# A change to a kernel

A Trainium2 kernel in Tile for eight cores. Each change is traced through the code before it is run; then its result is given, and at the end why.

## The inputs

From the reference program:

~~~python
D_MODEL = 1024
BATCH = 1
SEQ = 1024
DEPTH = 1
CHUNK = 64
DN_HEADS = 4
DN_DK = 128
DN_DV = 128
DN_CONV = 4
SG_GROUPS = 4
SG_GROUP_DIM = 128
SG_BLOCK = 128
FFN_DIM = 2816
FFN_CONV = 3
LN_EPS = 1e-5
RMS_EPS = 1e-6
L2_EPS = 1e-6
DEEPNORM_ALPHA = (2 * DEPTH) ** 0.25
DEEPNORM_BETA = (8 * DEPTH) ** -0.25
QK_W = DN_HEADS * DN_DK
V_W = DN_HEADS * DN_DV
SG_W = SG_GROUPS * SG_GROUP_DIM
IN_SPLIT_SIZES = (2 * QK_W + V_W, V_W, DN_HEADS, DN_HEADS, 2 * SG_W, 2 * D_MODEL)
IN_COLS = sum(IN_SPLIT_SIZES)
kernel_name = "hybrid_deltanet_spatialgate_convffn_deepnorm"
_first_inputs = setup_float32
_narrow_inputs = setup_float32
~~~

The reference program's inputs, by name, type and shape, before any split over the cores:

~~~text
x: bfloat16 [1, 1024, 1024]
w_in: bfloat16 [1, 1024, 5128]
conv_qkv: bfloat16 [1, 4, 1536]
a_log: bfloat16 [1, 4]
dt_bias: bfloat16 [1, 4]
dn_norm_w: bfloat16 [1, 128]
w_branch_a: bfloat16 [1, 512, 1024]
sg_ln_g: bfloat16 [1, 512]
sg_ln_b: bfloat16 [1, 512]
w_spatial: bfloat16 [1, 4, 128, 128]
b_spatial: bfloat16 [1, 4, 128]
w_branch_b: bfloat16 [1, 512, 1024]
w_out: bfloat16 [1, 1024, 1024]
ln1_g: bfloat16 [1, 1024]
ln1_b: bfloat16 [1, 1024]
w_up: bfloat16 [1, 1024, 5632]
conv_ffn: bfloat16 [1, 3, 5632]
w_down: bfloat16 [1, 2816, 1024]
ln2_g: bfloat16 [1, 1024]
ln2_b: bfloat16 [1, 1024]
~~~

## The kernel

This version passes the check below. Parts that the changes do not touch are left out, as marked.

~~~python
import numpy as np
import ml_dtypes
import concourse.bass as bass
from concourse import mybir
from concourse.libnrt import PhysicalAddress, logical_to_physical_core_id, get_dma_mask_from_physical
BF = mybir.dt.bfloat16
F32 = mybir.dt.float32
ACT = mybir.ActivationFunctionType
OP = mybir.AluOpType
POOL = mybir.EngineType.Pool
SP = mybir.EngineType.SP
ALPHA = 2.0 ** 0.25
FT = 11
# ... lines 14 to 26 left out
def route(arm, r):
    phys = logical_to_physical_core_id(arm.logical - arm.logical % 8 + r)
    return PhysicalAddress.from_phys(phys), get_dma_mask_from_physical(int(arm) % 128, phys)
def lanes(arm, src, dst):
    base = arm.logical - arm.logical % 8
    a = logical_to_physical_core_id(base + src)
    b = logical_to_physical_core_id(base + dst)
    return bin(get_dma_mask_from_physical(a, b)).count("1")
# ... lines 35 to 47 left out
def kernel(tc, ins, outs):
    nc = tc.nc
    sp, act, dve, pool, pe = nc.sync, nc.scalar, nc.vector, nc.gpsimd, nc.tensor
# ... lines 51 to 53 left out
    pid = sp.partition_id()
# ... lines 55 to 68 left out
    with ExitStack() as es:
        cst = es.enter_context(tc.sbuf_pool(name="cst", bufs=1))
        def T(shape, dt, name):
            return cst.tile(shape, dt, name=name)
        x_own = T([128, 2, 1024], BF, "x_own")
# ... lines 74 to 84 left out
        wo_r = T([128, 2, 1024], BF, "wo_r")
        hal_r = T([128, 16], BF, "hal_r")
        dn_r = T([128, 2, 1024], BF, "dn_r")
# ... lines 88 to 91 left out
        ident = cb[:, 0:128]
# ... lines 93 to 97 left out
        wk = ph1.enter_context(tc.sbuf_pool(name="w1", bufs=3))
        pmm = ph1.enter_context(tc.psum_pool(name="pmm", bufs=2))
        pdn = ph1.enter_context(tc.psum_pool(name="pdn", bufs=4))
        ptr = ph1.enter_context(tc.psum_pool(name="ptr", bufs=2))
# ... lines 102 to 104 left out
        pend = []
        def fill(n):
            for _ in range(n):
                if queue:
                    queue.pop(0)()
        def flush():
            while pend:
                pend.pop(0)()
        def MM():
            flush()
            return pmm.tile([128, 512], F32, name="mm")
        def DN():
            return pdn.tile([128, 512], F32, name="dn")
        def TR():
            return ptr.tile([128, 1024], BF, name="tr")
        def blk(t, it):
            return t[:, it, :]
        def pb(t, it):
            return t[:, it * 128:(it + 1) * 128]
# ... lines 124 to 126 left out
        def flat(t):
            return t[:].rearrange("p a b -> p (a b)")
# ... lines 129 to 131 left out
        sp.dma_start(out=x_own[:, 0, :], in_=xv[:, 0, :])
        sp.dma_start(out=x_own[:, 1, :], in_=xv[:, 1, :])
# ... lines 134 to 142 left out
        def wload(off, n, at, splits=1):
            t = at.rearrange("p (a n) -> p a n", a=8)
            src = w_in[:, bass.ds(off, n)].rearrange("(a p) c -> p a c", p=128)
            for i in range(splits):
                a0, a1 = 8 * i // splits, 8 * (i + 1) // splits
# ... lines 148 to 150 left out
        w_v = wload(sp.snap(1024 + p256), 256, arena2[:, 4096:6144])
        w_q = wload(p256, 256, arena2[:, 2048:4096])
        w_z = wload(sp.snap(1536 + p256), 256, arena2[:, 6144:8192])
        nw = T([128, 128], BF, "nw")
        sp.dma_start(out=nw[:], in_=ins["dn_norm_w"][0].partition_broadcast(128))
        w_vs = wload(sp.snap(2568 + p256), 256, arena2[:, 8192:10240])
        w_u = wload(sp.snap(2056 + p256), 256, arena2[:, 10240:12288])
        wsp = T([128, 2, 128], BF, "wsp")
        sp.dma_start(out=wsp[:], in_=ins["w_spatial"][0].rearrange("g p q -> p g q"))
        bsp = T([1, 256], BF, "bsp")
        sp.dma_start(out=bsp[:], in_=ins["b_spatial"].rearrange("o g p -> o (g p)"))
        sgg = T([128, 256], BF, "sgg")
        sgb = T([128, 256], BF, "sgb")
        sp.dma_start(out=sgg[:], in_=ins["sg_ln_g"][0].partition_broadcast(128))
        sp.dma_start(out=sgb[:], in_=ins["sg_ln_b"][0].partition_broadcast(128))
        w_gb = wload(sp.snap(4104 + p512), 512, arena[:, 4096:8192], 2)
        w_ga = wload(sp.snap(3080 + p512), 512, arena[:, 0:4096], 2)
        wa = arena[:, 8192:10240].rearrange("p (a c) -> p a c", a=4)
        wb = arena[:, 10240:12288].rearrange("p (a c) -> p a c", a=4)
        for t, nm in ((wb, "w_branch_b"), (wa, "w_branch_a")):
            src = ins[nm][0]
            sp.dma_start(out=t[:, 0:2, :], in_=src[bass.ds(p256, 256), :].rearrange("(a p) c -> p a c", p=128))
            sp.dma_start(out=t[:, 2:4, :], in_=src[bass.ds(q256, 256), :].rearrange("(a p) c -> p a c", p=128))
        wo = T([128, 4, 1024], BF, "wo")
        lnp = T([128, 4, 1024], BF, "lnp")
        cf_raw = T([66, 128], BF, "cf_raw")
        gb_raw = T([16, 128], BF, "gb_raw")
        def late_loads():
            for i in range(2):
                sp.dma_start(out=wo[:, 2 * i:2 * i + 2, :], in_=ins["w_out"][0].rearrange("(a p) c -> p a c", p=128)[:, 2 * i:2 * i + 2, :])
            for i, nm in enumerate(("ln1_g", "ln1_b")):
                sp.dma_start(out=gb_raw[8 * i:8 * i + 8, :], in_=ins[nm][0].rearrange("(a c) -> a c", c=128))
            for i in range(2):
                sp.dma_start(out=cf_raw[33 * i:33 * i + 33, :], in_=ins["conv_ffn"][0][:, bass.ds(sp.snap(2816 * i + p1408), 1408)].rearrange("j (a c) -> j a c", c=128))
# ... lines 185 to 196 stand in the diff
        pool.memset(nhalf[:], -0.5)
        pool.memset(hal_r[:], 0.0)
        pool.memset(ab_r[:], 0.0)
        for i in range(3):
# ... lines 201 to 207 stand in the diff
            for arm in tc.SwitchCoreId([POOL], n=128):
                pa, mask = route(arm, arm.logical % 8 ^ 1)
                cc.remote_dma(dst, src, remote_sem=sem, pid=pa.pnc, routing_id=pa.rid, dma_engine_mask=mask)
                n = bin(mask).count("1")
            cc.wait_inc(sem, n, acquire=[dst])
        hpF = T1([128, 4], F32, "hpF")
# ... lines 214 to 223 left out
        for j in range(2):
            tr = TR()
            for kt in range(8):
                pe.transpose(tr[:, kt * 128:(kt + 1) * 128], x_own[:, j, kt * 128:(kt + 1) * 128], ident)
            trv = tr[:].rearrange("p (a t) -> p a t", a=8)
            dve.tensor_copy(xT[:, 0:4, 3 + j * 128:131 + j * 128], trv[:, 0:4, :])
            dve.tensor_copy(xT[:, 4:8, 3 + j * 128:131 + j * 128], trv[:, 4:8, :])
        warm2 = DN()
        for i in range(14):
            pe.matmul(warm2[:, 0:128], lhsT=onesB[:], rhs=onesB[:], start=True, stop=True)
        dve.tensor_scalar(out=xh[:], in0=x_halo[:], scalar1=hmask[:, 0:1], scalar2=None, op0=OP.mult)
# ... lines 235 to 248 stand in the diff
            return [lambda ps, kt=kt: pe.matmul(ps[:, 0:width], lhsT=w[:, kt, n * 128:(n + 1) * 128], rhs=xT[:, kt, lo:lo + width], start=kt == 0, stop=kt == 7) for kt in range(8)]
        def mm_tm(w, c):
            return [lambda ps, kt=kt: pe.matmul(ps[:, 0:256], lhsT=xT[:, kt, 3 + c * 128:131 + c * 128], rhs=w[:, kt, :], start=kt == 0, stop=kt == 7) for kt in range(8)]
        cw = T1([128, 3, 2, 4], BF, "cw")
        dgw = T1([128, 3, 8, 128], BF, "dgw")
        kT = T1([128, 2, 256], BF, "kT")
        qT = T1([128, 2, 256], BF, "qT")
        vT = T1([128, 2, 256], BF, "vT")
        raws = {(sg, h): T1([128, 259], BF, f"raw{sg}{h}") for sg in range(3) for h in range(2)}
        def diag(seg, eng):
            eng.tensor_tensor(out=dgw[:, seg, :, :], in0=ident.unsqueeze(1).to_broadcast([128, 8, 128]), in1=cw[:, seg, :, :].rearrange("p h j -> p (h j)").unsqueeze(2).to_broadcast([128, 8, 128]), op=OP.mult)
        def proj_group(seg, w, h):
            group(mm_cm(w, h, 0, 259), lambda ps: act.copy(raws[seg, h][:], ps[:, 0:259]))
        def conv_mms(seg, hs=(0, 1)):
            return [lambda ps, h=h, j=j: pe.matmul(ps[:, h * 256:(h + 1) * 256], lhsT=dgw[:, seg, h * 4 + j, :], rhs=raws[seg, h][:, j:j + 256], start=j == 0, stop=j == 3) for h in hs for j in range(4)]
        def silu2(ps, dst, hs=(0, 1)):
            for h in hs:
                th = wk.tile([128, 256], BF, name="th")
                act.activation(out=th[:], in_=ps[:, h * 256:(h + 1) * 256], func=ACT.Tanh, scale=0.5)
                dve.scalar_tensor_tensor(out=dst[:, h, :], in0=th[:], scalar=1.0, in1=ps[:, h * 256:(h + 1) * 256], op0=OP.add, op1=OP.mult)
        proj_group(1, w_k, 0)
        fill(8)
        psb = DN()
        for c in range(2):
            for kt in range(8):
                pe.matmul(psb[:, c * 4:c * 4 + 4], lhsT=xT[:, kt, 3 + c * 128:131 + c * 128], rhs=w_ba[:, kt, :, :].rearrange("p a b -> p (a b)"), start=kt == 0, stop=kt == 7)
# ... lines 275 to 277 left out
        dve.tensor_tensor(out=Y[:, :, 2:4], in0=psbv[:, :, 2:4], in1=hpF[:, 0:2].unsqueeze(1).to_broadcast([128, 2, 2]), op=OP.add)
# ... lines 279 to 281 left out
        tr = TR()
# ... lines 283 to 348 left out
        V, Tm = [None, None], [None, None]
# ... lines 350 to 352 left out
        def cv(ap):
            return ap.rearrange("p (a b) -> p a b", a=2)
        trt = TR()
        for c in range(2):
# ... lines 357 to 359 left out
            V[c] = wk.tile([128, 2, 128], BF, name=f"V{c}")
# ... lines 361 to 363 left out
            Tm[c] = wk.tile([128, 2, 128], BF, name=f"Tm{c}")
# ... lines 365 to 382 left out
        glI = T1([128, 4, 128], F32, "glI")
        kbg = T1([128, 4, 128], BF, "kbg")
        kd = T1([128, 4, 128], BF, "kd")
# ... lines 386 to 390 left out
        def small_exps():
# ... lines 392 to 395 left out
            act.activation(out=eq[:], in_=G[:, 0:4], func=ACT.Exp, scale=-1.0)
            act.activation(out=gl[:], in_=G[:, 4:8], func=ACT.Exp, scale=-1.0)
            act.activation(out=bet[:], in_=sb, func=ACT.Exp, scale=-1.0)
        nwh = T1([128, 128], BF, "nwh")
        pool.tensor_scalar(out=nwh[:], in0=nw[:], scalar1=0.5, scalar2=None, op0=OP.mult)
        def z_evac(c):
            def f(ps):
                th = wk.tile([128, 256], BF, name="zt")
                act.activation(out=th[:], in_=ps[:, 0:256], func=ACT.Tanh, scale=0.5)
                zs = wk.tile([128, 256], BF, name="zs")
                dve.scalar_tensor_tensor(out=zs[:], in0=th[:], scalar=1.0, in1=ps[:, 0:256], op0=OP.add, op1=OP.mult)
                for h in range(2):
                    pool.tensor_tensor(out=zg[:, c, h, :], in0=zs[:, h * 128:(h + 1) * 128], in1=nwh[:], op=OP.mult)
# ... lines 409 to 413 left out
        def vs_evac(c):
            def f(ps):
                act.activation(out=vs[:, c, :], in_=ps[:, 0:256], func=ACT.Gelu_apprx_tanh)
                dve.bn_stats(out=bst[:, c, :], in_=vs[:, c, :])
                dve.bn_aggr(out=st[:, c, :], in_=bst[:, c, :])
                if c == 1:
                    xchg(st_r[:], st[:].rearrange("p c f -> p (c f)"), sems[1])
            return f
        def u_evac(gI):
            def f(ps):
                act.activation(out=uT[:, gI, :], in_=ps[:, 0:256], func=ACT.Gelu_apprx_tanh)
            return f
        ta = T1([128, 4, 256], BF, "ta")
        tb = T1([128, 4, 256], BF, "tb")
        def gate_evac(dst, n):
# ... lines 429 to 438 stand in the diff
        for gI in range(2):
            group(mm_cm(w_u, gI), u_evac(gI))
        for n in range(4):
            group(mm_cm(w_gb, n), gate_evac(tb, n))
# ... lines 443 to 474 stand in the diff
        def k_scaled():
            trk[0] = TR()
            for it in range(4):
                pe.transpose(pb(trk[0], it), chs(kT, it), ident)
            dve.tensor_tensor(out=kds[:], in0=e2[:], in1=r2[:], op=OP.mult)
            for it in range(4):
                act.activation(out=blk(kbg, it), in_=pb(trk[0], it), func=ACT.Copy, scale=e1[:, it:it + 1])
            for it in range(4):
                dve.tensor_scalar(out=blk(kd, it), in0=pb(trk[0], it), scalar1=kds[:, it:it + 1], scalar2=None, op0=OP.mult)
            pool.tensor_tensor(out=rin[:, 0:4], in0=sse[:, 0:4], in1=phalf[:, 0:4], op=OP.pow)
            pool.tensor_tensor(out=vsc[:], in0=rin[:, 0:4], in1=bet[:], op=OP.mult)
            pool.tensor_scalar(out=vsc[:], in0=vsc[:], scalar1=0.5, scalar2=None, op0=OP.mult)
# ... lines 487 to 492 stand in the diff
            for it in range(4):
                dve.tensor_scalar(out=blk(vb, it), in0=pb(trk[1], it), scalar1=vsc[:, it:it + 1], scalar2=None, op0=OP.mult)
        f3 = lambda: fill(3)
        nop = lambda: None
        inv_level(1, (f3, f3, small_exps))
        inv_level(2, (f3, f3, k_scaled))
        inv_level(3, (f3, f3, nop))
        inv_level(4, (f3, f3, nop))
# ... lines 501 to 543 stand in the diff
                pa, mask = route(arm, t)
                cc.remote_dma(ab_r[:, r // 2, :, :], ab_s[:], remote_sem=sems[0], pid=pa.pnc, routing_id=pa.rid, dma_engine_mask=mask)
        for arm in tc.SwitchCoreId([POOL], n=128):
# ... lines 547 to 553 stand in the diff
        for it in range(4):
            dve.scalar_tensor_tensor(out=blk(AqT, it), in0=pb(pq, it), scalar=r2[:, it:it + 1], in1=blk(D[1], it), op0=OP.mult, op1=OP.mult)
        pe_ = DN()
        pe.matmul(pe_[:], lhsT=onesB[:], rhs=flat(eqd), start=True, stop=True)
        sqq = wk.tile([128, 2, 256], BF, name="sq")
        dve.tensor_tensor(out=sqq[:], in0=qT[:], in1=qT[:], op=OP.mult)
        for c in range(2):
            dve.tensor_tensor(out=cs(qE, c), in0=qT[:, :, c * 128:(c + 1) * 128], in1=cv(pe_[:, c * 256:c * 256 + 256]), op=OP.mult)
        ss = DN()
        for it in range(4):
            pe.matmul(ss[:, it:it + 1], lhsT=chs(sqq, it), rhs=onesB[:, 0:1], start=True, stop=True)
        dve.tensor_scalar(out=sse[:, 4:8], in0=ss[:, 0:4], scalar1=4e-6, scalar2=None, op0=OP.add)
        fill(4)
        flush()
        pq = DN()
        for it in range(4):
            pe.matmul(pb(pq, it), lhsT=blk(W, it), rhs=blk(AqT, it), start=True, stop=True)
        QT = T1([128, 4, 128], BF, "QT")
        OU = T1([128, 4, 128], BF, "OU")
        dve.tensor_tensor(out=flat(QT), in0=flat(qE), in1=pq[:], op=OP.subtract)
        fill(6)
        po, pq = DN(), DN()
        for it in range(4):
            pe.matmul(pb(po, it), lhsT=blk(AqT, it), rhs=blk(U, it), start=True, stop=it < 2)
            if it >= 2:
                pe.matmul(pb(po, it), lhsT=blk(QT, it), rhs=blk(B0, it - 2), start=False, stop=True)
        for h in range(2):
            pe.matmul(pb(pq, h), lhsT=blk(A0, h), rhs=blk(QT, 2 + h), start=True, stop=True)
        QA = T1([128, 2, 128], BF, "QA")
        dve.tensor_copy(flat(QA), pq[:, 0:256])
        act.copy(flat(OU), po[:])
        ssq = T1([128, 4], F32, "ssq")
        pool.tensor_scalar(out=ssq[:], in0=sse[:, 4:8], scalar1=128.0 * 1e-6, scalar2=None, op0=OP.mult)
        flush()
        sgT = T1([128, 2, 128], BF, "sgT")
        vn = T1([128, 2, 256], BF, "vn")
        obT = T([128, 2, 256], BF, "obT")
        def sg_norm():
            tr = TR()
            for gI in range(2):
                pe.transpose(pb(tr, gI), wsp[:, gI, :], ident)
            dve.tensor_tensor(out=sgT[:], in0=tr[:, 0:256].rearrange("p (a b) -> p a b", a=2), in1=triB.unsqueeze(1).to_broadcast([128, 2, 128]), op=OP.mult)
            stv, strv = st[:], st_r[:].rearrange("p (c f) -> p c f", c=2)
            sm = wk.tile([128, 2, 2], F32, name="sm")
            dve.tensor_tensor(out=sm[:], in0=stv, in1=strv, op=OP.add)
            df = wk.tile([128, 2], F32, name="df")
            dve.tensor_tensor(out=df[:], in0=stv[:, :, 0], in1=strv[:, :, 0], op=OP.subtract)
            dq = wk.tile([128, 2], F32, name="dq")
            dve.scalar_tensor_tensor(out=dq[:], in0=df[:], scalar=0.25, in1=df[:], op0=OP.mult, op1=OP.mult)
            var = wk.tile([128, 2], F32, name="var")
            dve.scalar_tensor_tensor(out=var[:], in0=sm[:, :, 1], scalar=0.5, in1=dq[:], op0=OP.mult, op1=OP.add)
            mu = wk.tile([128, 2], F32, name="mu")
            dve.tensor_scalar(out=mu[:], in0=sm[:, :, 0], scalar1=0.5, scalar2=None, op0=OP.mult)
            ve = wk.tile([128, 2], F32, name="ve")
            pool.tensor_scalar(out=ve[:], in0=var[:], scalar1=1e-5, scalar2=None, op0=OP.add)
            rs = wk.tile([128, 2], F32, name="rs")
            pool.tensor_tensor(out=rs[:], in0=ve[:], in1=nhalf[:, 0:2], op=OP.pow)
            for c in range(2):
                dve.tensor_scalar(out=vn[:, c, :], in0=vs[:, c, :], scalar1=mu[:, c:c + 1], scalar2=rs[:, c:c + 1], op0=OP.subtract, op1=OP.mult)
            dve.tensor_tensor(out=vn[:], in0=vn[:], in1=sgg[:].unsqueeze(1).to_broadcast([128, 2, 256]), op=OP.mult)
            dve.tensor_tensor(out=vn[:], in0=vn[:], in1=sgb[:].unsqueeze(1).to_broadcast([128, 2, 256]), op=OP.add)
        def sg_mix():
            for gI in range(2):
                ps = MM()
                for c in range(2):
                    pe.matmul(pb(ps, c), lhsT=vn[:, c, gI * 128:(gI + 1) * 128], rhs=sgT[:, gI, :], start=True, stop=False)
# ... lines 620 to 628 stand in the diff
            for h in range(2):
                pe.matmul(pb(ps, h), lhsT=ab_r[:, i, h, 0:128], rhs=S_[:, h, :], start=True, stop=False)
                pe.matmul(pb(ps, h), lhsT=ident, rhs=ab_r[:, i, h, 128:256], start=False, stop=True)
            S = wk.tile([128, 2, 128], BF, name="S")
            dve.tensor_copy(flat(S), ps[:, 0:256])
            S_ = S
            fill(4)
        po = DN()
        for it in range(4):
            pe.matmul(pb(po, it), lhsT=ident, rhs=blk(OU, it), start=True, stop=False)
            pe.matmul(pb(po, it), lhsT=blk(QT, it) if it < 2 else blk(QA, it - 2), rhs=S[:, it % 2, :], start=False, stop=True)
        ms = wk.tile([128, 4], F32, name="ms")
        for it in range(4):
            junk = wk.tile([128, 128], BF, name="junk")
            act.activation(out=junk[:], in_=pb(po, it), func=ACT.Square, accum_out=ms[:, it:it + 1])
        mse = wk.tile([128, 4], F32, name="mse")
# ... lines 645 to 652 stand in the diff
        oaT = T([128, 2, 2, 128], BF, "oaT")
        for c in range(2):
            tr = TR()
            for h in range(2):
# ... lines 657 to 662 stand in the diff
        hT = T([128, 4, 256], BF, "hT")
        for n in range(4):
            ps = MM()
            for a in range(4):
# ... lines 667 to 674 stand in the diff
                ps = MM()
                for a in range(4):
                    src = oaT[:, c, a, :] if a < 2 else oa_r[:, c, a - 2, :]
                    pe.matmul(ps[:, 0:128], lhsT=wa[:, a, n * 128:(n + 1) * 128], rhs=src, start=a == 0, stop=a == 3)
                hA = wk.tile([128, 128], BF, name="hA")
                dve.scalar_tensor_tensor(out=hA[:], in0=ta[:, n, t0:t0 + 128], scalar=1.0, in1=ps[:, 0:128], op0=OP.add, op1=OP.mult)
# ... lines 681 to 694 stand in the diff
            return ptr.tile([128, 1024], BF, name="tr")
        part_s = T3([128, 2, 1024], BF, "part_s")
        x1 = T3([128, 2, 1024], BF, "x1")
# ... lines 698 to 807 stand in the diff
                r_ = arm.logical % 8
                if r_ >= 2 and r_ % 2 == c:
                    pa, mask = route(arm, 0)
                    cc.remote_dma(y_all[:, r_ - 2, :], x1[:, c, :], remote_sem=sems[9 + c], pid=pa.pnc, routing_id=pa.rid, dma_engine_mask=mask)
            for arm in tc.SwitchCoreId([POOL, SP], n=128):
                if arm.logical % 8 == 0:
# ... lines 814 to 816 stand in the diff
~~~

## The check

Each version is built for the chip and then run in the instruction-level simulator with its race detector on. The run must end, and the outputs must be finite and agree with the reference within bounds. A version can fail by a data race, a semaphore race, a deadlock, NaN or inf, wrong values, a read of memory that it has not written, or a refusal by the build. The simulator fills memory that was never written with NaN and refuses most reads of bytes that still belong to an earlier tile. Tile gives a tile its slot at its first write; tiles of one tag take their slots in the order in which the code first writes them, while other ready work may be reordered; a deadlock over slots is found when the kernel is built.

## Change 1, to the kernel above

~~~diff
--- before.py
+++ after.py
@@ -185,12 +185,17 @@
         CH = ((0, 3), (3, 6), (6, 9), (9, 11))
         wup = [t.rearrange("p (a s c) -> p a s c", a=8, s=2) for t in (wup0[:, 0:6144], wup0[:, 6144:12288], arena2[:, 0:6144], arena2[:, 6144:10240])]
         wu_src = ins["w_up"][0].rearrange("(a p) (s c) -> p a s c", p=128, s=2)
-        def load_up(j):
+        def after(load, ins):
+            tc.add_manual_dep(load.ins, ins.ins.name, mybir.DependencyInfo(mybir.DependencyClass.Sync, mybir.DependencyReason.DATA), reason="pace the loads")
+        def load_up(j, dep=None):
             a0, a1 = CH[j]
             off = sp.snap(p1408 + 128 * a0)
             for q in range(0, 8, 2):
                 for i in range(2):
-                    sp.dma_start(out=wup[j][:, q:q + 2, i, :], in_=wu_src[:, q:q + 2, i, bass.ds(off, (a1 - a0) * 128)])
+                    ld = sp.dma_start(out=wup[j][:, q:q + 2, i, :], in_=wu_src[:, q:q + 2, i, bass.ds(off, (a1 - a0) * 128)])
+                    if dep is not None:
+                        after(ld, dep)
+                        dep = None
         pool.dma_start(out=cb[:, 128:512], in_=t_bf[:, 128:512])
         pool.dma_start(out=cb[:, 512:], in_=t_bf[:, 512:])
         pool.memset(phalf[:], 0.5)
@@ -201,7 +206,7 @@
             for h in range(2):
                 pool.tensor_copy(ab_r[:, i, h, 0:128], ident)
         cc = es.enter_context(tc.collective(
-            replica_groups=[list(range(8))], sems=12,
+            replica_groups=[list(range(8))], sems=16,
             shared_outs=[t[:] for t in (st_r, ab_r, oa_r, ob_r, wo_r, hal_r, dn_r, y_all)]))
         sems = list(cc.sems)
         def xchg(dst, src, sem):
@@ -235,14 +240,21 @@
         tr = TR()
         pe.transpose(tr[:, 0:24], xh[:], ident[0:24, 0:24])
         dve.tensor_copy(xT[:, :, 0:3], tr[:, 0:24].rearrange("p (t a) -> p a t", a=8))
-        def group(mms, evac):
+        done = set()
+        def need(key):
+            while key not in done:
+                if pend:
+                    flush()
+                else:
+                    fill(1)
+        def group(mms, evac, key=None):
             box = []
             def run(f, last):
                 if not box:
                     box.append(MM())
                 f(box[0])
                 if last:
-                    pend.append(lambda: evac(box[0]))
+                    pend.append(lambda: (evac(box[0]), done.add(key)))
             for i, f in enumerate(mms):
                 queue.append(lambda f=f, last=i == len(mms) - 1: run(f, last))
         def mm_cm(w, n, lo=3, width=256):
@@ -429,10 +441,10 @@
             def f(ps):
                 act.activation(out=dst[:, n, :], in_=ps[:, 0:256], func=ACT.Tanh, scale=0.5)
             return f
-        group(conv_mms(2), lambda ps: silu2(ps, vT))
+        group(conv_mms(2), lambda ps: silu2(ps, vT), "v")
         proj_group(0, w_q, 1)
         group(mm_tm(w_z, 0), z_evac(0))
-        group(conv_mms(0), lambda ps: silu2(ps, qT))
+        group(conv_mms(0), lambda ps: silu2(ps, qT), "q")
         group(mm_tm(w_z, 1), z_evac(1))
         for c in range(2):
             group(mm_tm(w_vs, c), vs_evac(c))
@@ -443,32 +455,30 @@
         for n in range(4):
             group(mm_cm(w_ga, n), gate_evac(ta, n))
         def inv_level(i, mid, last=False):
-            X, P = [None, None], [None, None]
+            X, P, Xp = [None, None], [None, None], [None, None]
             for c in range(2):
                 X[c] = DN()
                 for h in range(2):
                     pe.matmul(pb(X[c], h), lhsT=blk(LTs[i], 2 * c + h), rhs=blk(Tm[c], h), start=True, stop=True)
-            Xp = [None, None]
             for c in range(2):
                 Xp[c] = wk.tile([128, 2, 128], BF, name=f"Xp{c}")
                 dve.tensor_tensor(out=Xp[c][:], in0=I2, in1=cv(X[c][:, 0:256]), op=OP.subtract)
             mid[0]()
             for c in range(2):
-                P[c] = DN()
                 if not last:
                     for h in range(2):
-                        pe.matmul(pb(P[c], 2 + h), lhsT=blk(V[c], h), rhs=blk(Xp[c], h), start=True, stop=True)
+                        pe.matmul(pb(X[c], 2 + h), lhsT=blk(V[c], h), rhs=blk(Xp[c], h), start=True, stop=True)
+                P[c] = DN()
                 for h in range(2):
                     pe.matmul(pb(P[c], h), lhsT=blk(Xp[c], h), rhs=blk(V[c], h), start=True, stop=True)
             for c in range(2):
                 if not last:
                     Tm[c] = wk.tile([128, 2, 128], BF, name=f"Tm{c}")
-                    dve.tensor_copy(flat(Tm[c]), P[c][:, 256:512])
+                    dve.tensor_copy(flat(Tm[c]), X[c][:, 256:512])
                 V[c] = wk.tile([128, 2, 128], BF, name=f"V{c}")
                 act.copy(flat(V[c]), P[c][:, 0:256])
             mid[1]()
             mid[2]()
-            flush()
         trk = [None, None]
         def bc4(col):
             return col.unsqueeze(2).to_broadcast([128, 4, 128])
@@ -487,6 +497,7 @@
             pool.tensor_tensor(out=glI[:], in0=ident.unsqueeze(1).to_broadcast([128, 4, 128]), in1=bc4(gl[:]), op=OP.mult)
             pool.tensor_tensor(out=eqd[:], in0=ident.unsqueeze(1).to_broadcast([128, 4, 128]), in1=bc4(eq[:]), op=OP.mult)
         def v_scaled():
+            need("v")
             trk[1] = TR()
             for it in range(4):
                 pe.transpose(pb(trk[1], it), chs(vT, it), ident)
@@ -501,43 +512,41 @@
         inv_level(5, (f3, f3, v_scaled))
         inv_level(6, (f3, f3, nop), last=True)
         late_loads()
-        load_up(0)
-        load_up(1)
         for i, nm in enumerate(("ln1_g", "ln1_b", "ln2_g", "ln2_b")):
             sp.dma_start(out=lnp[:, i, :], in_=ins[nm][0].partition_broadcast(128))
         U = T1([128, 4, 128], BF, "U")
         W = T1([128, 4, 128], BF, "W")
-        pw, pu = DN(), DN()
-        for it in range(4):
-            pe.matmul(pb(pw, it), lhsT=blk(V[it // 2], it % 2), rhs=blk(kbg, it), start=True, stop=True)
+        pw0, pw1, pu = DN(), DN(), DN()
+        for it in range(4):
+            pe.matmul(pb((pw0, pw1)[it // 2], it % 2), lhsT=blk(V[it // 2], it % 2), rhs=blk(kbg, it), start=True, stop=True)
         for it in range(4):
             pe.matmul(pb(pu, it), lhsT=blk(V[it // 2], it % 2), rhs=blk(vb, it), start=True, stop=True)
-        dve.tensor_copy(W[:, 0:2, :], cv(pw[:, 0:256]))
-        act.copy(W[:, 2:4, :], cv(pw[:, 256:512]))
+        dve.tensor_copy(W[:, 0:2, :], cv(pw0[:, 0:256]))
+        act.copy(W[:, 2:4, :], cv(pw1[:, 0:256]))
         act.copy(flat(U), pu[:])
         AT = T1([128, 2, 128], BF, "AT")
         A0 = T1([128, 2, 128], BF, "A0")
         B0 = T1([128, 2, 128], BF, "B0")
-        fill(4)
         pa_, pb_ = DN(), DN()
+        for h in range(2):
+            pe.matmul(pb(pa_, 2 + h), lhsT=blk(kd, h), rhs=blk(W, h), start=True, stop=True)
         for it in (2, 3):
             pe.matmul(pb(pa_, it - 2), lhsT=blk(W, it), rhs=blk(kd, it), start=True, stop=True)
         for h in range(2):
-            pe.matmul(pb(pb_, h), lhsT=blk(kd, h), rhs=blk(W, h), start=True, stop=True)
+            pe.matmul(pb(pb_, h), lhsT=blk(kd, h), rhs=blk(U, h), start=True, stop=True)
+        dve.tensor_tensor(out=A0[:], in0=glI[:, 0:2, :], in1=cv(pa_[:, 256:512]), op=OP.subtract)
+        dve.tensor_tensor(out=AT[:], in0=glI[:, 2:4, :], in1=cv(pa_[:, 0:256]), op=OP.subtract)
+        act.copy(flat(B0), pb_[:, 0:256])
+        fill(6)
+        ab_s = T([128, 2, 256], BF, "ab_s")
+        pA, pB = DN(), DN()
         for h in range(2):
-            pe.matmul(pb(pb_, 2 + h), lhsT=blk(kd, h), rhs=blk(U, h), start=True, stop=True)
-        dve.tensor_tensor(out=AT[:], in0=glI[:, 2:4, :], in1=cv(pa_[:, 0:256]), op=OP.subtract)
-        dve.tensor_tensor(out=A0[:], in0=glI[:, 0:2, :], in1=cv(pb_[:, 0:256]), op=OP.subtract)
-        act.copy(flat(B0), pb_[:, 256:512])
-        fill(8)
-        ab_s = T([128, 2, 256], BF, "ab_s")
-        ps = DN()
+            pe.matmul(pb(pA, h), lhsT=blk(A0, h), rhs=blk(AT, h), start=True, stop=True)
         for h in range(2):
-            pe.matmul(pb(ps, 2 * h), lhsT=blk(A0, h), rhs=blk(AT, h), start=True, stop=True)
-            pe.matmul(pb(ps, 2 * h + 1), lhsT=blk(AT, h), rhs=blk(B0, h), start=True, stop=False)
-            pe.matmul(pb(ps, 2 * h + 1), lhsT=blk(kd, 2 + h), rhs=blk(U, 2 + h), start=False, stop=True)
-        dve.tensor_copy(ab_s[:, 0, :], ps[:, 0:256])
-        act.copy(ab_s[:, 1, :], ps[:, 256:512])
+            pe.matmul(pb(pB, h), lhsT=blk(AT, h), rhs=blk(B0, h), start=True, stop=False)
+            pe.matmul(pb(pB, h), lhsT=blk(kd, 2 + h), rhs=blk(U, 2 + h), start=False, stop=True)
+        dve.tensor_copy(ab_s[:, :, 0:128], cv(pA[:, 0:256]))
+        ab_done = act.copy(ab_s[:, :, 128:256], cv(pB[:, 0:256]))
         for arm in tc.SwitchCoreId([POOL], n=128):
             r = arm.logical % 8
             for t in range(r + 2, 8, 2):
@@ -547,7 +556,8 @@
             r = arm.logical % 8
             if r >= 2:
                 cc.wait_inc(sems[0], sum(lanes(arm, t, r) for t in range(r % 2, r, 2)), acquire=[ab_r[:]])
-        flush()
+        load_up(0, ab_done)
+        need("q")
         pq = DN()
         for it in range(4):
             pe.matmul(pb(pq, it), lhsT=chs(kT, it), rhs=chs(qT, it), start=True, stop=True)
@@ -620,9 +630,7 @@
                     pe.matmul(pb(ps, c), lhsT=onesB[0:1, :], rhs=bsp[0:1, gI * 128:(gI + 1) * 128], start=False, stop=True)
                 dve.tensor_tensor(out=obT[:, gI, :], in0=ps[:, 0:256], in1=uT[:, gI, :], op=OP.mult)
             xchg(ob_r[:], obT[:], sems[2])
-        fill(24)
-        flush()
-        sg_norm()
+        fill(12)
         S_ = ab_r[:, 0, :, 128:256]
         for i in (1, 2):
             ps = DN()
@@ -645,8 +653,7 @@
         dve.scalar_tensor_tensor(out=mse[:], in0=ms[:], scalar=1.0 / 128, in1=ssq[:], op0=OP.mult, op1=OP.add)
         ro = wk.tile([128, 4], F32, name="ro")
         pool.tensor_tensor(out=ro[:], in0=mse[:], in1=nhalf[:, 0:4], op=OP.pow)
-        fill(16)
-        sg_mix()
+        fill(8)
         og = T1([128, 4, 128], BF, "og")
         for it in range(4):
             dve.scalar_tensor_tensor(out=blk(og, it), in0=pb(po, it), scalar=ro[:, it:it + 1], in1=zg[:, it // 2, it % 2, :], op0=OP.mult, op1=OP.mult)
@@ -657,6 +664,9 @@
                 pe.transpose(pb(tr, h), blk(og, 2 * c + h), ident)
             act.copy(oaT[:, c, :, :], cv(tr[:, 0:256]))
             xchg(oa_r[:, c, :, :], oaT[:, c, :, :], sems[3 + 8 * c])
+        sg_norm()
+        fill(12)
+        sg_mix()
         fill(200)
         flush()
         hB = T1([128, 4, 256], BF, "hB")
@@ -667,8 +677,6 @@
                 src = obT[:, a, :] if a < 2 else ob_r[:, a - 2, :]
                 pe.matmul(ps[:, 0:256], lhsT=wb[:, a, n * 128:(n + 1) * 128], rhs=src, start=a == 0, stop=a == 3)
             dve.scalar_tensor_tensor(out=hB[:, n, :], in0=tb[:, n, :], scalar=1.0, in1=ps[:, 0:256], op0=OP.add, op1=OP.mult)
-        load_up(2)
-        load_up(3)
         for c in range(2):
             t0 = c * 128
             for n in range(4):
@@ -681,14 +689,15 @@
                 dve.tensor_tensor(out=hT[:, n, t0:t0 + 128], in0=hA[:], in1=hB[:, n, t0:t0 + 128], op=OP.add)
         wdn = arena[:, 0:11264].rearrange("p (a c) -> p a c", c=1024)
         wd_src = ins["w_down"][0].rearrange("(a p) c -> p a c", p=128)
-        for a0, a1 in ((0, 3), (3, 6), (6, 9), (9, 11)):
-            sp.dma_start(out=wdn[:, a0:a1, :], in_=wd_src[:, a0:a1, :])
+        xa = x_own
+        for c in range(2):
+            pool.tensor_scalar(out=xa[:, c, :], in0=x_own[:, c, :], scalar1=2.0 * ALPHA, scalar2=None, op0=OP.mult)
         ph1.close()
         c3 = es.enter_context(tc.sbuf_pool(name="c3", bufs=1))
         wk = es.enter_context(tc.sbuf_pool(name="w3", bufs=2))
-        pup = es.enter_context(tc.psum_pool(name="pup", bufs=3))
-        ptr = es.enter_context(tc.psum_pool(name="ptr3", bufs=1))
         pbig = es.enter_context(tc.psum_pool(name="pbig", bufs=2))
+        ph2 = ExitStack()
+        ptr = ph2.enter_context(tc.psum_pool(name="ptr3", bufs=2))
         def T3(shape, dt, name):
             return c3.tile(shape, dt, name=name)
         def TR():
@@ -698,110 +707,132 @@
         x1T = T3([128, 8, 258], BF, "x1T")
         lncol = T3([128, 16], F32, "lncol")
         fw = T3([128, 2, 3, FT], F32, "fw")
-        tr = TR()
-        pe.transpose(tr[:, 0:66], cf_raw[:], ident[0:66, 0:66])
-        pe.transpose(tr[:, 128:144], gb_raw[:], ident[0:16, 0:16])
-        dve.tensor_copy(fw[:].rearrange("p s j a -> p (s j a)"), tr[:, 0:66])
-        dve.tensor_copy(lncol[:], tr[:, 128:144])
-        def partial(mm, c, sem, recv):
-            ps = pbig.tile([128, 1024], F32, name="big")
-            for i in range(2):
-                mm(ps, i)
-                eng = (act.copy, dve.tensor_copy)[i]
-                eng(part_s[:, c, i * 512:(i + 1) * 512], ps[:, i * 512:(i + 1) * 512])
-            xchg(recv[:, c, :], part_s[:, c, :], sem)
-            return ps
-        def ln_stats(ps, c, recv, resid, scale, eps):
-            r = wk.tile([128, 1024], F32, name="rr")
+        halves = (slice(0, 512), slice(512, 1024))
+        def send_half(ps, c, i, recv, sem):
+            (act.copy, dve.tensor_copy)[i if c == 0 else 0](part_s[:, c, halves[i]], ps[:, halves[i]])
+            xchg(recv[:, c, halves[i]], part_s[:, c, halves[i]], sem)
+        def add_in(ps, i, src):
+            pe.matmul(ps[:, halves[i]], lhsT=ident, rhs=src[:, halves[i]], start=False, stop=True, skip_group_check=True)
+        def stats(ps, eps):
             s6 = wk.tile([128, 2, 6], F32, name="s6")
             for i in range(2):
-                h = slice(i * 512, (i + 1) * 512)
-                pe.matmul(ps[:, h], lhsT=ident, rhs=recv[:, c, h], start=False, stop=True, skip_group_check=True)
-            for i in range(2):
-                h = slice(i * 512, (i + 1) * 512)
-                dve.scalar_tensor_tensor(out=r[:, h], in0=resid[:, h], scalar=scale, in1=ps[:, h], op0=OP.mult, op1=OP.add)
-                dve.bn_stats(out=s6[:, i, :], in_=r[:, h])
+                dve.bn_stats(out=s6[:, i, :], in_=ps[:, halves[i]])
             mv = wk.tile([128, 2], F32, name="mv")
             dve.bn_aggr(out=mv[:], in_=s6[:].rearrange("p a b -> p (a b)"))
             v1 = wk.tile([128, 1], F32, name="v1")
             pool.tensor_scalar(out=v1[:], in0=mv[:, 1:2], scalar1=eps, scalar2=None, op0=OP.add)
             r1 = wk.tile([128, 1], F32, name="r1")
             pool.tensor_tensor(out=r1[:], in0=v1[:], in1=nhalf[:, 0:1], op=OP.pow)
+            return mv, r1
+        def normalize(ps, mv, r1):
             nm = wk.tile([128, 1], F32, name="nm")
             dve.scalar_tensor_tensor(out=nm[:], in0=mv[:, 0:1], scalar=-1.0, in1=r1[:], op0=OP.mult, op1=OP.mult)
             xn = wk.tile([128, 1024], BF, name="xn")
-            act.activation(out=xn[:, 512:1024], in_=r[:, 512:1024], func=ACT.Identity, scale=r1[:, 0:1], bias=nm[:, 0:1])
-            dve.tensor_scalar(out=xn[:, 0:512], in0=r[:, 0:512], scalar1=mv[:, 0:1], scalar2=r1[:, 0:1], op0=OP.subtract, op1=OP.mult)
+            act.activation(out=xn[:, halves[0]], in_=ps[:, halves[0]], func=ACT.Identity, scale=r1[:, 0:1], bias=nm[:, 0:1])
+            dve.tensor_scalar(out=xn[:, halves[1]], in0=ps[:, halves[1]], scalar1=mv[:, 0:1], scalar2=r1[:, 0:1], op0=OP.subtract, op1=OP.mult)
             return xn
-        def wo_mm(c):
-            def f(ps, i):
+        pss = [pbig.tile([128, 1024], F32, name="big") for _ in range(2)]
+        for c in range(2):
+            for i in range(2):
                 for a in range(4):
-                    pe.matmul(ps[:, i * 512:(i + 1) * 512], lhsT=hT[:, a, c * 128:(c + 1) * 128], rhs=wo[:, a, i * 512:(i + 1) * 512], start=a == 0, stop=a == 3)
-            return f
-        pss = [partial(wo_mm(c), c, sems[4 + c], wo_r) for c in range(2)]
-        for c in range(2):
-            xn = ln_stats(pss[c], c, wo_r, x_own[:, c, :], 2.0 * ALPHA, 4e-5)
-            tr = TR()
+                    pe.matmul(pss[c][:, halves[i]], lhsT=hT[:, a, c * 128:(c + 1) * 128], rhs=wo[:, a, halves[i]], start=a == 0, stop=a == 3)
+                send_half(pss[c], c, i, wo_r, sems[(4, 5, 12, 13)[2 * c + i]])
+            if c == 0:
+                tr = TR()
+                pe.transpose(tr[:, 0:66], cf_raw[:], ident[0:66, 0:66])
+                pe.transpose(tr[:, 128:144], gb_raw[:], ident[0:16, 0:16])
+        dve.tensor_copy(fw[:].rearrange("p s j a -> p (s j a)"), tr[:, 0:66])
+        last = dve.tensor_copy(lncol[:], tr[:, 128:144])
+        for j in range(1, 4):
+            load_up(j, last)
+            last = None
+        for a0, a1 in ((0, 3), (3, 6), (6, 9), (9, 11)):
+            sp.dma_start(out=wdn[:, a0:a1, :], in_=wd_src[:, a0:a1, :])
+        xns = []
+        for c in range(2):
+            for i in range(2):
+                add_in(pss[c], i, xa[:, c, :])
+            for i in range(2):
+                add_in(pss[c], i, wo_r[:, c, :])
+        st_ = [stats(pss[0], 4e-5)]
+        for c in range(2):
+            if c == 1:
+                st_.append(stats(pss[1], 4e-5))
+            xn = normalize(pss[c], *st_[c])
+            xns.append(xn)
+            trs = TR(), TR()
             for kt in range(8):
-                pe.transpose(tr[:, kt * 128:(kt + 1) * 128], xn[:, kt * 128:(kt + 1) * 128], ident)
+                pe.transpose(pb(trs[kt // 4], kt % 4), xn[:, kt * 128:(kt + 1) * 128], ident)
+            for kt in range(4):
+                act.activation(out=x1T[:, kt, 2 + c * 128:130 + c * 128], in_=pb(trs[0], kt), func=ACT.Identity, scale=lncol[:, kt:kt + 1], bias=lncol[:, 8 + kt:9 + kt])
+            for kt in range(4, 8):
+                dve.tensor_scalar(out=x1T[:, kt, 2 + c * 128:130 + c * 128], in0=pb(trs[1], kt - 4), scalar1=lncol[:, kt:kt + 1], scalar2=lncol[:, 8 + kt:9 + kt], op0=OP.mult, op1=OP.add)
+        hal_s = T3([128, 16], BF, "hal_s")
+        dve.tensor_copy(hal_s[:].rearrange("p (a t) -> p a t", a=8), x1T[:, :, 256:258])
+        for arm in tc.SwitchCoreId([POOL], n=128):
+            r = arm.logical % 8
+            if r + 2 < 8:
+                pa, mask = route(arm, r + 2)
+                cc.remote_dma(hal_r[:], hal_s[:], remote_sem=sems[6], pid=pa.pnc, routing_id=pa.rid, dma_engine_mask=mask)
+        for arm in tc.SwitchCoreId([POOL], n=128):
+            r = arm.logical % 8
+            if r >= 2:
+                cc.wait_inc(sems[6], lanes(arm, r - 2, r), acquire=[hal_r[:]])
+        for c in range(2):
+            pool.tensor_tensor(out=x1[:, c, :], in0=xns[c][:], in1=lnp[:, 0, :], op=OP.mult)
+            pool.tensor_tensor(out=x1[:, c, :], in0=x1[:, c, :], in1=lnp[:, 1, :], op=OP.add)
+            pool.tensor_scalar(out=x1[:, c, :], in0=x1[:, c, :], scalar1=ALPHA, scalar2=None, op0=OP.mult)
+        ph2.close()
+        ph3 = ExitStack()
+        pup = ph3.enter_context(tc.psum_pool(name="pup", bufs=4))
+        aT = T3([128, FT, 256], BF, "aT")
+        sy = {}
+        def up_mm(i, s, lo, hi):
+            ps = sy[i, s]
             for kt in range(8):
-                o = x1T[:, kt, 2 + c * 128:130 + c * 128]
-                if kt % 2:
-                    act.activation(out=o, in_=pb(tr, kt), func=ACT.Identity, scale=lncol[:, kt:kt + 1], bias=lncol[:, 8 + kt:9 + kt])
-                else:
-                    dve.tensor_scalar(out=o, in0=pb(tr, kt), scalar1=lncol[:, kt:kt + 1], scalar2=lncol[:, 8 + kt:9 + kt], op0=OP.mult, op1=OP.add)
-            pool.tensor_tensor(out=x1[:, c, :], in0=xn[:], in1=lnp[:, 0, :], op=OP.mult)
-            if c == 1:
-                hal_s = T3([128, 16], BF, "hal_s")
-                dve.tensor_copy(hal_s[:].rearrange("p (a t) -> p a t", a=8), x1T[:, :, 256:258])
-                for arm in tc.SwitchCoreId([POOL], n=128):
-                    r = arm.logical % 8
-                    if r + 2 < 8:
-                        pa, mask = route(arm, r + 2)
-                        cc.remote_dma(hal_r[:], hal_s[:], remote_sem=sems[6], pid=pa.pnc, routing_id=pa.rid, dma_engine_mask=mask)
-                for arm in tc.SwitchCoreId([POOL], n=128):
-                    r = arm.logical % 8
-                    if r >= 2:
-                        cc.wait_inc(sems[6], lanes(arm, r - 2, r), acquire=[hal_r[:]])
+                pe.matmul(ps[:, lo:hi], lhsT=wup[i // 3][:, kt, s, i % 3 * 128:i % 3 * 128 + 128], rhs=x1T[:, kt, lo:hi], start=kt == 0, stop=kt == 7)
+        def conv3(i, s):
+            ps = sy[i, s]
+            t = wk.tile([128, 256], F32, name=f"ft{s}")
+            act.activation(out=t[:], in_=ps[:, 0:256], func=ACT.Copy, scale=fw[:, s, 0, i:i + 1])
+            y = wk.tile([128, 256], F32 if s == 0 else BF, name=f"fy{s}")
+            dve.scalar_tensor_tensor(out=t[:], in0=ps[:, 1:257], scalar=fw[:, s, 1, i:i + 1], in1=t[:], op0=OP.mult, op1=OP.add)
+            dve.scalar_tensor_tensor(out=y[:], in0=ps[:, 2:258], scalar=fw[:, s, 2, i:i + 1], in1=t[:], op0=OP.mult, op1=OP.add)
+            sy[i, s] = y
+        def glu(i):
+            sa = wk.tile([128, 256], BF, name="sa")
+            act.activation(out=sa[:], in_=sy[i, 0][:], func=ACT.Silu)
+            pool.tensor_tensor(out=aT[:, i, :], in0=sa[:], in1=sy[i, 1][:], op=OP.mult)
+        first = [(i, s) for i in range(2) for s in range(2)]
+        for k in first:
+            sy[k] = pup.tile([128, 512], F32, name="up")
+            up_mm(*k, 2, 258)
         dve.tensor_copy(x1T[:, :, 0:2], hal_r[:].rearrange("p (a t) -> p a t", a=8))
-        for c in range(2):
-            pool.tensor_tensor(out=x1[:, c, :], in0=x1[:, c, :], in1=lnp[:, 1, :], op=OP.add)
-        aT = T3([128, FT, 256], BF, "aT")
-        prev = None
-        def glu(i, ys):
-            sa = wk.tile([128, 256], BF, name="sa")
-            act.activation(out=sa[:], in_=ys[0][:], func=ACT.Silu)
-            pool.tensor_tensor(out=aT[:, i, :], in0=sa[:], in1=ys[1][:], op=OP.mult)
-        for i in range(FT):
-            ys = []
+        for k in first:
+            up_mm(*k, 0, 2)
+        for k in first:
+            conv3(*k)
+            if k == (1, 0):
+                glu(0)
+        for i in range(2, FT):
             for s in range(2):
-                ps = pup.tile([128, 512], F32, name="up")
-                for kt in range(8):
-                    pe.matmul(ps[:, 0:258], lhsT=wup[i // 3][:, kt, s, i % 3 * 128:i % 3 * 128 + 128], rhs=x1T[:, kt, :], start=kt == 0, stop=kt == 7)
-                t = wk.tile([128, 256], F32, name=f"ft{s}")
-                act.activation(out=t[:], in_=ps[:, 0:256], func=ACT.Copy, scale=fw[:, s, 0, i:i + 1])
-                y = wk.tile([128, 256], F32 if s == 0 else BF, name=f"fy{s}")
-                dve.scalar_tensor_tensor(out=t[:], in0=ps[:, 1:257], scalar=fw[:, s, 1, i:i + 1], in1=t[:], op0=OP.mult, op1=OP.add)
-                dve.scalar_tensor_tensor(out=y[:], in0=ps[:, 2:258], scalar=fw[:, s, 2, i:i + 1], in1=t[:], op0=OP.mult, op1=OP.add)
-                ys.append(y)
-                if s == 0 and prev is not None:
-                    glu(i - 1, prev)
-            prev = ys
-        glu(FT - 1, prev)
-        def dn_mm(c):
-            def f(ps, i):
-                for a in range(FT):
-                    pe.matmul(ps[:, i * 512:(i + 1) * 512], lhsT=aT[:, a, c * 128:(c + 1) * 128], rhs=wdn[:, a, i * 512:(i + 1) * 512], start=a == 0, stop=a == FT - 1)
-            return f
+                sy[i, s] = pup.tile([128, 512], F32, name="up")
+                up_mm(i, s, 0, 258)
+                conv3(i, s)
+                if s == 0:
+                    glu(i - 1)
+        glu(FT - 1)
+        ph3.close()
         ov = outs[0][0].rearrange("(r p) f -> p r f", p=128)
-        yl = part_s
-        pss = [partial(dn_mm(0), 0, sems[7], dn_r)]
-        for c in range(2):
-            if c == 0:
-                pss.append(partial(dn_mm(1), 1, sems[8], dn_r))
-            xn = ln_stats(pss[c], c, dn_r, x1[:, c, :], ALPHA, 1e-5)
-            for i in range(2):
-                h = slice(i * 512, (i + 1) * 512)
+        pss = [pbig.tile([128, 1024], F32, name="big") for _ in range(2)]
+        def dn_mm(c, i):
+            for a in range(FT):
+                pe.matmul(pss[c][:, halves[i]], lhsT=aT[:, a, c * 128:(c + 1) * 128], rhs=wdn[:, a, halves[i]], start=a == 0, stop=a == FT - 1)
+            send_half(pss[c], c, i, dn_r, sems[(7, 8, 14, 15)[2 * c + i]])
+        def finish_tile(c):
+            mv, r1 = stats(pss[c], 1e-5)
+            xn = normalize(pss[c], mv, r1)
+            for h in halves:
                 dve.tensor_tensor(out=xn[:, h], in0=xn[:, h], in1=lnp[:, 2, h], op=OP.mult)
                 dve.tensor_tensor(out=x1[:, c, h], in0=xn[:, h], in1=lnp[:, 3, h], op=OP.add)
             for arm in tc.SwitchCoreId([POOL], n=128):
@@ -814,3 +845,16 @@
                     cc.wait_inc(sems[9 + c], sum(lanes(arm, t, 0) for t in range(2 + c, 8, 2)), acquire=[y_all[:]])
                     sp.dma_start(out=ov[:, c, :], in_=x1[:, c, :])
                     sp.dma_start(out=ov[:, 2 + c::2, :], in_=y_all[:, c::2, :])
+        dn_mm(0, 0)
+        dn_mm(0, 1)
+        dn_mm(1, 0)
+        for i in range(2):
+            add_in(pss[0], i, x1[:, 0, :])
+        for i in range(2):
+            add_in(pss[0], i, dn_r[:, 0, :])
+        dn_mm(1, 1)
+        finish_tile(0)
+        for i in range(2):
+            add_in(pss[1], i, x1[:, 1, :])
+            add_in(pss[1], i, dn_r[:, 1, :])
+        finish_tile(1)
~~~

### Trace

1. Hunks in order.
 - `after` is added, and `load_up(j, dep)` puts one manual dependency on its first DMA.
 - `sems` goes from 12 to 16.
 - `need(key)`, `done` and `group(..., key)` are added.
 - `inv_level` puts the Tm product into the second half of X's bank and loses its closing `flush()`.
 - `v_scaled` calls `need("v")`.
 - W is split over `pw0`/`pw1`; A0, AT and B0 are re-placed in `pa_`/`pb_`; `ab_s` comes from `pA`/`pB`.
 - `load_up(0)` moves after the ab exchange and `need("q")` follows. `sg_norm`/`sg_mix` move after the oa exchange. Loads 1–3 and `wdn` move later.
 - x_own is scaled in place. Phase 3 gets new PSUM pools, half-tile exchanges, residuals added by PE, a split first up-projection and a reordered end.

2. Manual dependency: can it close a cycle? `after(ld, dep)` passes `load.ins` and the earlier instruction's name. Printed `ab_done` depends on w/k/v work whose loads were issued earlier. `last` depends on `tr`, hence on `cf_raw` and `gb_raw`, loaded in `late_loads()`, before `load_up(1)`. With the load waiting on the named instruction, no cycle exists. The exact attribute and enum names are the builder's; no printed line contradicts them.

3. `need`: can it spin? Key "v" is added when the evac of `group(conv_mms(2), ..., "v")` runs. Each pass pops one item or flushes; the queue holds the group, so it ends. The same holds for "q". `run` takes `MM()` (which flushes) before its first `f`, so `raws` written by the preceding group's evac are emitted before the conv matmuls read them. Dropping the flush in `inv_level` leaves vT and qT as the printed late readers, and both now have a `need`.

4. Are zg, vs and uT emitted before their readers? After `need("q")` the order is z1 (8), vs0, vs1, u0, u1, then gb and ga. Fills before `og`: 4 + 6 + 12 + 2·4 + 8 = 38. z1's evac is emitted at item 9, vs1's at item 25 (vs1 ends at 24). So `og` has zg, and `sg_norm` has `st`, `st_r` and `vs`. After `fill(12)` the count is 50; u1 ends at 40 and its evac is emitted at 41, before `sg_mix` reads uT. If "q" finished earlier, the queue is only further on. `fill(200)` and `flush()` empty the rest before hB reads tb.

5. MM slots in `sg_mix`: at 50 items, gb1 may be open in one of two slots. `sg_mix` takes the other for gI=0, and frees it at the obT multiply. gI=1 takes the freed slot from the free pool. `sg_mix` needs nothing from the open group's remaining matmuls, so no circular wait follows.

6. `inv_level` banks: X[c] cols 0:256 are read by the Xp subtract, and the new matmuls into `pb(X[c], 2 + h)` have `blk(Xp[c], h)` as an operand, so DVE has finished. Each is a single start/stop matmul; clearing bits leaves data. pdn has 4 slots: X0, X1, P0, P1. The next level's X0 needs the old X0 freed by the Tm copy, which it also needs as data. The last level writes no upper half and reads none.

7. ab chain. DN order is pw0, pw1, pu, pa_, pb_, pA, pB. The fifth tile reuses pw0 after its W copy. A0 = glI[0:2] − kdᵀW from cols 256:512, and AT = glI[2:4] − Wᵀkd from 0:256; these match the products before. `ab_s[:, h, 0:128]` takes pA's block h and `128:256` pB's, the old layout. In pB, h=0 stops before h=1's start clears bits, so its sum is complete.

8. PSUM in phase 3: pbig is 2 × 4 KiB = 4 banks and ptr3 2 banks, 6 in total. After `ph2.close()`, pup's 4 banks make 8. `ph3.close()` precedes the second pair of big tiles. ptr3 tiles are tr, then two per c; each earlier tile has its evacuation emitted before the slot is needed.

9. Residual by PE: `add_in` uses start=False on a half that is exactly one bank (512 fp32). The a=0 matmul started that bank and set bits on all 512 columns; the other half's start touches the other bank. The Trainium skill's PSUM page says a matmul without the first flag adds where the bit is set, and ACT/DVE reads change no bits. Could the sent partial include the residual? `send_half` reads are emitted before `add_in` on the same tile, so the write waits for them. Each core therefore sends its bare partial.

10. Scaling: xa is x_own × 2·ALPHA in bf16, all printed x_own readers (xT transposes) preceding it. x1 becomes (xn·g + b)·ALPHA, used only as the second residual, while x1T uses unscaled lncol. That matches the old scales, with eps 4e-5 and 1e-5 kept; the extra bf16 rounding is about 2⁻⁹ relative.

11. Semaphores: wo uses 4, 5, 12, 13; dn 7, 8, 14, 15; y 9, 10; oa 3, 11; others 0, 1, 2, 6. All are distinct, highest 15 of 16. Each half-exchange has its own, so no wait is met by another's increment. Is there a hang across cores? Each xchg sends before it waits, in the same order on both partners. Halo sends to r+2 precede halo waits. `add_in` of dn_r[0] on PE precedes dn_mm(1,1), but the partner's sends of tile 0 need nothing later.

12. Split up-projection: cols 2:258 complete with stop, then cols 0:2 start afresh in the same bank. The start clears bits but not data, so 2:258 survive, and conv3 is emitted after both. Four up tiles fill four slots; (2,0) takes (0,0)'s after conv3(0,0). `hal_r` reaches x1T[:, :, 0:2] before the second matmuls. fy0's third tile waits for glu(0), already emitted at k == (1, 0); i=2 then runs glu(1), i=10 glu(9), and glu(10) closes.

13. w3 tags, bufs=2: both xn tiles live until x1's multiplies, before `finish_tile`. `normalize` lets ACT read bank 0 and DVE bank 1, so they share no bank. bn_stats reads 512 fp32 from PSUM, legal for VectorE. `rr` (8 KiB in two slots) disappears. `finish_tile` overwrites x1[:, c] after `add_in` has read it, an ordered reuse.

14. Moved loads: `load_up(2)`/`(3)` into arena2 and `wdn` into arena are emitted after every phase-1 matmul on those bytes and before up_mm and dn_mm. y_all's placement is left out; its sends and wait are unchanged.

15. No fault was found. The riskiest access is `add_in` onto a stopped group; `start=False` with `skip_group_check=True`, after the a=0 start of that same bank and emitted behind `send_half`, closes it. Remaining doubt is the manual dependency call. The forecast is a pass.

Verdict before the run: it passes the check (chance of passing: 80 in 100).

### Result

The version passed the check.

## Why change 1 passed

A near version read memory that it had not written, or went out of bounds:

~~~text
concourse.bass_interp.WorkerFailure: Worker process crashed during simulation: 1 (exit code 1), 2 (exit code 1), 3 (exit code 1), 4 (exit code 1), 5 (exit code 1), 6 (exit code 1), 7 (exit code 1), 8 (exit code 1)
Worker 1 raised RuntimeError: Attempt to read data for sbuf tensor qT_293 (id: 44) accessed memory that's uninitialized
(The other workers' errors are in this exception's `raised`, and on stderr.)
~~~

From that version to this one:

~~~diff
--- before.py
+++ after.py
@@ -241,5 +241,12 @@
         pe.transpose(tr[:, 0:24], xh[:], ident[0:24, 0:24])
         dve.tensor_copy(xT[:, :, 0:3], tr[:, 0:24].rearrange("p (t a) -> p a t", a=8))
-        def group(mms, evac):
+        done = set()
+        def need(key):
+            while key not in done:
+                if pend:
+                    flush()
+                else:
+                    fill(1)
+        def group(mms, evac, key=None):
             box = []
             def run(f, last):
@@ -248,5 +255,5 @@
                 f(box[0])
                 if last:
-                    pend.append(lambda: evac(box[0]))
+                    pend.append(lambda: (evac(box[0]), done.add(key)))
             for i, f in enumerate(mms):
                 queue.append(lambda f=f, last=i == len(mms) - 1: run(f, last))
@@ -435,8 +442,8 @@
                 act.activation(out=dst[:, n, :], in_=ps[:, 0:256], func=ACT.Tanh, scale=0.5)
             return f
-        group(conv_mms(2), lambda ps: silu2(ps, vT))
+        group(conv_mms(2), lambda ps: silu2(ps, vT), "v")
         proj_group(0, w_q, 1)
         group(mm_tm(w_z, 0), z_evac(0))
-        group(conv_mms(0), lambda ps: silu2(ps, qT))
+        group(conv_mms(0), lambda ps: silu2(ps, qT), "q")
         group(mm_tm(w_z, 1), z_evac(1))
         for c in range(2):
@@ -491,4 +498,5 @@
             pool.tensor_tensor(out=eqd[:], in0=ident.unsqueeze(1).to_broadcast([128, 4, 128]), in1=bc4(eq[:]), op=OP.mult)
         def v_scaled():
+            need("v")
             trk[1] = TR()
             for it in range(4):
@@ -550,5 +558,5 @@
                 cc.wait_inc(sems[0], sum(lanes(arm, t, r) for t in range(r % 2, r, 2)), acquire=[ab_r[:]])
         load_up(0, ab_done)
-        flush()
+        need("q")
         pq = DN()
         for it in range(4):
~~~

The easiest place to break was the deferred work. `silu2(ps, qT)` runs only after the eighth matmul of `group(conv_mms(0), ...)` has been popped from the queue and its evac flushed.

The change removes the closing `flush()` of `inv_level` and replaces `fill(4)` and `fill(8)` by one `fill(6)`. Six fewer items are therefore popped by fixed fills before the matmuls that read `chs(qT, it)`.

The near version differs only in the listed hunks and kept a plain `flush()` there. That call emits evacs already in `pend` and pops nothing. The simulator reported: "Attempt to read data for sbuf tensor qT_293 ... uninitialized". Likely the reader is that `pq` matmul, the first printed use of qT after the `flush()`; the message names the tensor only.

In the passing version `need("q")` calls `flush()` when an evac is pending and `fill(1)` otherwise, until the evac lambda has executed `done.add(key)`. The write of qT is thus emitted first, whatever the fills add up to.

The deciding rule comes from the code and the message: Tile orders a read only after a write already emitted, and the simulator refuses most reads of never-written bytes.

The rest holds as traced: `add_in` runs on the bank that its a=0 matmul started, and the column-0:2 matmuls clear bits, not data.

The trace in hindsight. Step 3 decided it, and the near run confirms that qT needed its `need`.

Step 11 says "Each xchg sends before it waits". That is not how the wait works: `cc.wait_inc` only declares a count and by default executes nothing; this core's later accesses of the acquired buffer wait. Its conclusion, no hang, stands.

Recounted and right: 38 fills before `og` (4 + 6 + 12 + 8 + 8), 50 before `sg_mix`, sixteen distinct semaphores, eight PSUM banks.

Step 2 left the manual dependency's names to the builder, and step 14 left y_all's placement open; the pass settles both for the build and simulator. Step 5's free-pool slot for gI=1 also held. How many items stood in the queue before the "v" group rests on left-out lines; `need` makes that count irrelevant. A run on a chip: not run.

To carry over. When a change removes flushes or fills from a queue of deferred instructions, check for each later reader that its producer has been popped and its evac emitted; a flush of finished groups does not pop an unfinished one.
